# A change to a kernel

A Trainium2 kernel in Tile. Each change is traced through the code before it is run; then its result is given, and at the end why.

## The inputs

From the reference program:

~~~python
D_MODEL = 1024
BATCH = 1
SEQ = 256
DEPTH = 2
CHUNK = 64
N_A = DEPTH // 2
N_B = DEPTH - N_A
EPS = 1e-6
POOL_WINDOWS = (2, 4, 8, 16)
N_POOL = len(POOL_WINDOWS)
POOL_GD = D_MODEL // N_POOL
N_HEADS = 8
QK_NOPE = 128
QK_ROPE = 64
V_DIM = 128
Q_RANK = 384
KV_RANK = 256
ROPE_THETA = 10000.0
ATTN_SCALE = 1.0 / math.sqrt(QK_NOPE + QK_ROPE)
Q_BLOCK = 128
N_GROUPS = 4
EXPERTS_PER_GROUP = 8
N_EXPERTS = N_GROUPS * EXPERTS_PER_GROUP
TOP_K = 2
D_EXPERT = 512
ROW_BLOCK = 256
kernel_name = "yoco_pool_mla_hier_moe"
_drawn_inputs = setup_inputs
def setup_inputs(seed: int = 0) -> dict:
    key = jax.random.key(seed)
    ks = iter(jax.random.split(key, 32))
    f32 = jnp.float32
    def nrm(shape, fan_in):
        return jax.random.normal(next(ks), shape, f32) * (fan_in ** -0.5)
    def gain(shape):
        return 1.0 + 0.02 * jax.random.normal(next(ks), shape, f32)
    def small(shape, s=0.01):
        return s * jax.random.normal(next(ks), shape, f32)
    return {
        "x": jax.random.normal(next(ks), (BATCH, SEQ, D_MODEL), f32),
        "pool_norm": gain((N_A, D_MODEL)),
        "pool_w": nrm((N_A, N_POOL, POOL_GD, POOL_GD), POOL_GD),
        "pool_b": small((N_A, N_POOL, POOL_GD)),
        "pool_scale": gain((N_A, D_MODEL)),
        "kv_in_norm": gain((D_MODEL,)),
        "w_dkv": nrm((D_MODEL, KV_RANK + QK_ROPE), D_MODEL),
        "kv_norm": gain((KV_RANK,)),
        "w_uk": nrm((KV_RANK, N_HEADS * QK_NOPE), KV_RANK),
        "w_uv": nrm((KV_RANK, N_HEADS * V_DIM), KV_RANK),
        "attn_norm": gain((N_B, D_MODEL)),
        "wq_down": nrm((N_B, D_MODEL, Q_RANK), D_MODEL),
        "q_norm": gain((N_B, Q_RANK)),
        "wq_up": nrm((N_B, Q_RANK, N_HEADS * (QK_NOPE + QK_ROPE)), Q_RANK),
        "wo": nrm((N_B, N_HEADS * V_DIM, D_MODEL), N_HEADS * V_DIM),
        "ffn_norm": gain((DEPTH, D_MODEL)),
        "router_group_w": nrm((DEPTH, D_MODEL, N_GROUPS), D_MODEL),
        "router_group_b": small((DEPTH, N_GROUPS)),
        "router_expert_w": nrm((DEPTH, D_MODEL, N_EXPERTS), D_MODEL),
        "router_expert_b": small((DEPTH, N_EXPERTS)),
        "w_gate": nrm((DEPTH, N_EXPERTS, D_MODEL, D_EXPERT), D_MODEL),
        "w_up": nrm((DEPTH, N_EXPERTS, D_MODEL, D_EXPERT), D_MODEL),
        "w_down": nrm((DEPTH, N_EXPERTS, D_EXPERT, D_MODEL), D_EXPERT),
        "final_norm": gain((D_MODEL,)),
    }
def setup_inputs(seed=0):
    import zlib
    import numpy as np
    out = dict(_drawn_inputs(seed))
    spreads = {}
    factors = {'pool_b': 3.36,
     'kv_in_norm': 6.262,
     'kv_norm': 8.0,
     'attn_norm': 5.256,
     'q_norm': 8.0,
     'router_group_b': 8.0,
     'router_expert_b': 3.828,
     'final_norm': 2.904}
    for name, (base, spread) in spreads.items():
        noise = np.random.default_rng([zlib.crc32(name.encode()), seed]).standard_normal(out[name].shape)
        drawn = base * np.exp(spread * noise) if base else spread * noise
        out[name] = __import__('jax').numpy.asarray(drawn.astype(out[name].dtype))
    for name, factor in factors.items():
        out[name] = (out[name] * factor).astype(out[name].dtype)
    return out
~~~

## The kernel

This version passes the check below. Parts that the changes do not touch are left out, as marked.

~~~python
import math
from contextlib import ExitStack
import numpy as np
import concourse.bass as bass
import concourse.tile as tile
from concourse import mybir
from concourse.bass import ds
from concourse._compat import with_exitstack
F32 = mybir.dt.float32
BF16 = mybir.dt.bfloat16
F32R = mybir.dt.float32r
I32 = mybir.dt.int32
AF = mybir.ActivationFunctionType
OP = mybir.AluOpType
AX = mybir.AxisListType.X
P = 128
S = 256
D = 1024
DC = D // P
NH = 8
SCALE = 1.0 / math.sqrt(192.0)
EPS = 1e-6
WINDOWS = (2, 4, 8, 16)
NE = 32
CAP = 64
NPAIR = NE // 2
NB = 4
SLOTS = 22
NEG = -1e30
BIG = 1000.0
HIT = 1e30
WARM = (8, 5)
POOL_CHUNK = 0
MOE_CHUNK = (1, 1 + NPAIR * 12)
ATT_CHUNK = 1 + 2 * NPAIR * 12
NCHUNK = ATT_CHUNK + 11
C_POOLG, C_KVG, C_QG, C_CKVG, C_CQG, C_FFN, C_PB, C_PS, C_FN, C_COS, C_SIN, C_RW = \
    0, 8, 16, 24, 26, 29, 45, 53, 61, 69, 133, 197
C_END = C_RW + 2 * 288 + 4
@with_exitstack
def trunk(ctx: ExitStack, tc: tile.TileContext, x_d, w_d, small_d, rows_d, out_d):
    nc = tc.nc
    V, A, G, T = nc.vector, nc.scalar, nc.gpsimd, nc.tensor
    cst = ctx.enter_context(tc.tile_pool(name="cst", bufs=1))
    wk = ctx.enter_context(tc.tile_pool(name="wk", bufs=1))
    pp = ctx.enter_context(tc.tile_pool(name="pp", bufs=1, space=bass.MemoryType.PSUM))
    ctx.enter_context(tc.manual_schedule())
    PS_BUFS = {"g": 1, "u": 1, "t": 2, "c": 4}
    SB_BUFS = {"b4": 1, "b2": 4, "b1": 4}
    def ps(tag):
        return pp.tile([P, 512], F32, name="ps_" + tag, tag=tag, bufs=PS_BUFS[tag])
    def sb(shape, name, tag=None, bufs=1, dt=F32):
        return wk.tile(shape, dt, name=name, tag=tag or name, bufs=SB_BUFS.get(tag, bufs))
    x = cst.tile([P, 2, D], F32, name="x")
    for i in range(2):
        nc.sync.dma_start(x[:, i], x_d[i * P:(i + 1) * P])
    small = cst.tile([P, C_END], F32, name="small")
    nc.scalar.dma_start(small, small_d)
    rb = cst.tile([P, 2, 40], F32, name="rb")
    nc.scalar.dma_start(rb.rearrange("p l n -> p (l n)"),
                        bass.AP(tensor=rows_d.tensor, offset=rows_d.offset, ap=[[0, P], [1, 80]]))
    order = [POOL_CHUNK]
    order += list(range(MOE_CHUNK[0], MOE_CHUNK[0] + NPAIR * 12 - 12))
    order += [ATT_CHUNK]
    order += list(range(MOE_CHUNK[0] + NPAIR * 12 - 12, MOE_CHUNK[0] + NPAIR * 12))
# ... lines 66 to 70 left out
    def slot(dt=F32):
        return cst.tile([P, 2048], dt, name="slot", tag="slot", bufs=SLOTS)
# ... lines 73 to 81 left out
    def chunk(c):
        return where[c]
    def done(c, keep=False):
        del where[c]
        if keep:
            spare.append(c)
        else:
            load()
    def take(dt=F32):
        spare.pop()
        return slot(dt)
    def drop(n=1):
        spare.extend([None] * n)
    def give(n=1):
        del spare[:n]
        load(n)
# ... lines 98 to 100 left out
    G.iota(dif, pattern=[[1, P]], base=0, channel_multiplier=-1, allow_small_or_imprecise_dtypes=True)
# ... lines 102 to 105 left out
    G.iota(cnt, pattern=[[1, 16]], base=1, channel_multiplier=0, allow_small_or_imprecise_dtypes=True)
    slot_no = cst.tile([P, CAP], F32, name="slot_no")
    G.iota(slot_no, pattern=[[1, CAP]], base=int(BIG), channel_multiplier=0, allow_small_or_imprecise_dtypes=True)
    half = cst.tile([P, 2], F32, name="half")
    G.memset(half, -0.5)
    ident = cst.tile([P, P], F32, name="ident")
    V.tensor_scalar(ident, dif, 0.0, None, op0=OP.is_equal)
    tri = cst.tile([P, P], BF16, name="tri")
    V.tensor_scalar(tri, dif, 0.0, None, op0=OP.is_gt)
    ones_bf = cst.tile([P, P], BF16, name="ones_bf")
    V.memset(ones_bf, 1.0)
    zero_bf = cst.tile([P, P], BF16, name="zero_bf")
    V.memset(zero_bf, 0.0)
    match = cst.tile([P, 2, 8], F32, name="match")
    V.memset(match, 2 * HIT)
    def rsqrt(dst, src, scale):
        G.tensor_scalar(dst, src, scale, EPS, op0=OP.mult, op1=OP.add)
        G.tensor_tensor(dst, dst, half[:, 0:dst.shape[-1]], op=OP.pow)
    class Parts:
        def __init__(self, hi, lo):
            self.hi, self.lo = hi, lo
        def of(self, f):
            return Parts(f(self.hi), f(self.lo))
        def split(self, src):
            V.tensor_copy(self.hi, src)
            V.tensor_tensor(self.lo, src, self.hi.bitcast(F32), op=OP.subtract)
        def split_by(self, src, gains):
# ... lines 133 to 135 left out
            for f in n:
                V.scalar_tensor_tensor(self.lo[:, f], src[:, f], gains[:, f:f + 1], self.hi[:, f].bitcast(F32),
                                       op0=OP.mult, op1=OP.subtract)
    def product(o, a, b, start=True, stop=True):
        T.matmul(o, a.hi, b.hi, start=start, stop=False)
        T.matmul(o, a.hi, b.lo, start=False, stop=False)
        T.matmul(o, a.lo, b.hi, start=False, stop=stop)
    band = band_slot[:, 0:1536].rearrange("p (w t) -> p w t", w=4)
    rc = sb([P, 4, 16], "rc", "b1")
    ahead = sb([P, 384], "ahead", "b2")
    V.tensor_scalar(ahead, td, 0.0, BIG, op0=OP.is_lt, op1=OP.mult)
    V.tensor_add(ahead, ahead, td)
    for w, win in enumerate(WINDOWS):
        V.tensor_scalar(rc[:, w], cnt, float(win), 1.0 / win, op0=OP.min, op1=OP.mult)
        V.tensor_scalar(band[:, w], ahead, float(win), 1.0 / win, op0=OP.is_lt, op1=OP.mult)
    V.reciprocal(rc, rc)
    V.tensor_mul(band[:, :, 0:16], band[:, :, 0:16], rc)
    for o in (0, 256):
        V.tensor_sub(band[:, :, o:o + P], band[:, :, o:o + P], ident[:, None, :].to_broadcast([P, 4, P]))
    acc = sb([P, 2], "acc")
    rstd = sb([P, 2], "rstd_p")
    for i, (o, n) in enumerate(((0, 256), (256, 128))):
        junk = sb([P, D], "junk", "b4")
        A.activation(junk, x[:, i], AF.Square, accum_out=acc[:, i:i + 1])
        rsqrt(rstd[:, i:i + 1], acc[:, i:i + 1], 1.0 / D)
        V.tensor_scalar(band[:, :, o:o + n], band[:, :, o:o + n], rstd[:, i:i + 1], None, op0=OP.mult)
    def evac(k, dst, src):
        if k % 2:
            A.copy(dst, src)
        else:
            V.tensor_copy(dst, src)
    def by_row(col, dst):
        for hh in range(2):
# ... lines 169 to 174 left out
    bias_b, scale_b = by_row(C_PB, rows_slot[:, 0:D]), by_row(C_PS, rows_slot[:, D:])
    G.tensor_tensor(bias_b, bias_b, scale_b, op=OP.mult)
    pooled = pooled_slot.rearrange("p (c t) -> p c t", c=DC)
    for w in range(4):
        p = ps("c")
        for j in range(2):
            c = 2 * w + j
            T.matmul(p[:, j * 256:(j + 1) * 256], x[:, 0, c * P:(c + 1) * P], band[:, w, 0:256],
                     start=True, stop=False, skip_group_check=True)
            T.matmul(p[:, j * 256 + P:(j + 1) * 256], x[:, 1, c * P:(c + 1) * P], band[:, w, 256:384],
                     start=False, stop=True, skip_group_check=True)
        for j in range(2):
            c = 2 * w + j
            g = small[:, C_POOLG + c:C_POOLG + c + 1]
            if j:
                A.mul(pooled[:, c], p[:, j * 256:(j + 1) * 256], g)
            else:
                V.tensor_scalar(pooled[:, c], p[:, j * 256:(j + 1) * 256], g, None, op0=OP.mult)
    for l in range(2):
        w = small[:, C_RW + 288 * l:C_RW + 288 * (l + 1)].rearrange("p (k n) -> p k n", n=36)
        g = small[:, C_FFN + 8 * l:C_FFN + 8 * l + 8]
        G.tensor_tensor(w, w, g[:, :, None].to_broadcast([P, DC, 36]), op=OP.mult)
    G.memset(small[:, C_RW + 576:C_END], 0.0)
    pw = chunk(POOL_CHUNK)
    for i in range(2):
        G.tensor_tensor(x[:, i], x[:, i], bias_b, op=OP.add)
    for i in range(2):
        for hh in range(2):
            p = ps("c")
            for gg in range(2):
                for cb in range(2):
                    c = 4 * hh + 2 * gg + cb
                    T.matmul(p[:, gg * 256:(gg + 1) * 256], pooled[:, c, i * P:(i + 1) * P],
                             pw[:, c * 256:(c + 1) * 256], start=cb == 0, stop=cb == 1)
            tt = sb([P, 512], "tt", "b2")
            V.tensor_mul(tt, p, scale_b[:, hh * 512:(hh + 1) * 512])
            xx = x[:, i, hh * 512:(hh + 1) * 512]
            V.tensor_add(xx, xx, tt)
    load(3)
    done(POOL_CHUNK)
    class Route:
        pass
    def route_start(l):
        r = Route()
        r.l = l
        r.rstd = sb([P, 2], f"rstd{l}")
        r.lg = sb([P, 2, 40], "lg")
        r.g8 = sb([P, 2, 8], "g8")
        r.e8 = sb([P, 2, 8], "e8")
        r.el = sb([P, 2, NE], "el")
        r.mb = sb([P, 2, NE], "mb", dt=BF16)
        r.gw = sb([P, 2, NE], "gw")
        r.pos = sb([P, 2, NE], "pos")
        return r
    def warm(n):
        p = ps("u")
        for _ in range(n):
            T.matmul(p, zero_bf, zero_bf[:, 0:1].to_broadcast([P, 512]), start=True, stop=True)
    def route_half(r, i, hh):
        if hh == 0:
            r.acc = sb([P, 2], "accf", bufs=2)
            r.xT = sb([P, 2, 512], "xT", "b4")
        A.activation(r.xT[:, hh], x[:, i, hh * 512:(hh + 1) * 512], AF.Square, accum_out=r.acc[:, hh:hh + 1])
        p = ps("t")
        for k in range(4):
            kk = 4 * hh + k
            T.transpose(p[:, k * P:(k + 1) * P], x[:, i, kk * P:(kk + 1) * P], ident)
        V.tensor_copy(r.xT[:, hh], p)
    def route_block(r, i):
        l = r.l
        V.tensor_add(r.acc[:, 0:1], r.acc[:, 0:1], r.acc[:, 1:2])
        rsqrt(r.rstd[:, i:i + 1], r.acc[:, 0:1], 1.0 / D)
        yield
        p = ps("t")
        for k in range(DC):
            c = C_RW + 288 * l + 36 * k
            T.matmul(p[:, 0:40], r.xT[:, k // 4, k % 4 * P:(k % 4 + 1) * P], small[:, c:c + 40], start=k == 0, stop=k == DC - 1)
        yield
        lg, g8, e8, el = r.lg[:, i], r.g8[:, i], r.e8[:, i], r.el[:, i]
        V.scalar_tensor_tensor(lg, p[:, 0:40], r.rstd[:, i:i + 1], rb[:, l], op0=OP.mult, op1=OP.add)
        V.max(g8, lg[:, 32:40])
        V.tensor_copy(match[:, 0, 0:1], g8[:, 0:1])
        t8 = sb([P, 8], "t8", bufs=2)
        V.match_replace(t8, match[:, 0], lg[:, 32:40], HIT)
        V.tensor_scalar(t8[:, 0:4], t8[:, 0:4], HIT, NEG, op0=OP.is_lt, op1=OP.mult)
        V.tensor_tensor(el.rearrange("p (g e) -> p g e", e=8), lg[:, 0:32].rearrange("p (g e) -> p g e", e=8),
                        t8[:, 0:4, None].to_broadcast([P, 4, 8]), op=OP.add)
        V.max(e8, el)
        V.tensor_copy(match[:, 1, 0:2], e8[:, 0:2])
        t32 = sb([P, NE], "t32")
        V.match_replace(t32, match[:, 1], el, HIT)
        V.tensor_scalar(r.mb[:, i], t32, HIT, None, op0=OP.is_ge)
        gates(r, i)
        yield
    def gates(r, i):
        nm = sb([P, 2], "nm", bufs=2)
        V.tensor_scalar(nm[:, 0:1], r.e8[:, i, 0:1], -1.0, None, op0=OP.mult)
        V.tensor_scalar(nm[:, 1:2], r.g8[:, i, 0:1], -1.0, None, op0=OP.mult)
        ex = sb([P, NE], "ex")
        A.activation(ex, r.el[:, i], AF.Exp, bias=nm[:, 0:1])
        eg = sb([P, 8], "eg", bufs=2)
        sm = sb([P, 2], "smg", bufs=2)
        A.activation(eg, r.lg[:, i, 32:40], AF.Exp, bias=nm[:, 1:2], accum_out=sm[:, 0:1])
        V.scalar_tensor_tensor(ex, ex, 1.0, r.mb[:, i], op0=OP.mult, op1=OP.mult, accum_out=sm[:, 1:2])
        V.tensor_mul(sm[:, 0:1], sm[:, 0:1], sm[:, 1:2])
        V.reciprocal(sm[:, 0:1], sm[:, 0:1])
        V.tensor_scalar(r.gw[:, i], ex, sm[:, 0:1], None, op0=OP.mult)
    def route_end(r):
        r.acc = [ps("c") for _ in range(NB)]
        for p in r.acc:
            T.matmul(p, zero_bf, zero_bf[:, 0:1].to_broadcast([P, 512]), start=True, stop=False, skip_group_check=True)
        warm(WARM[0])
        mb = r.mb
        p = ps("t")
        T.matmul(p[:, 0:NE], tri, mb[:, 0], start=True, stop=True)
        T.matmul(p[:, NE:2 * NE], ones_bf, mb[:, 0], start=True, stop=False)
        T.matmul(p[:, NE:2 * NE], tri, mb[:, 1], start=False, stop=True)
        T.matmul(p[:, 2 * NE:3 * NE], ones_bf, mb[:, 0], start=True, stop=False)
        T.matmul(p[:, 2 * NE:3 * NE], ones_bf, mb[:, 1], start=False, stop=True)
        V.scalar_tensor_tensor(r.pos, mb, BIG, p[:, 0:2 * NE].rearrange("p (i e) -> p i e", i=2),
                               op0=OP.mult, op1=OP.add)
        r.first = prepare(r, 0)
        most = sb([P, 1], "most")
        V.tensor_reduce(most, p[:, 2 * NE:3 * NE], axis=AX, op=OP.max)
        r.flag = sb([P, 1], "flag", dt=I32)
        V.tensor_scalar(r.flag, most, float(CAP), None, op0=OP.is_gt)
        r.go = r.el
        V.scalar_tensor_tensor(r.go, r.pos, BIG + CAP, r.gw, op0=OP.is_ge, op1=OP.mult)
        warm(WARM[1])
        for hh in range(2):
            gather(r, r.first, hh)
        nm = sb([P, 1], "silu")
        A.activation(nm, half[:, 0:1], AF.Silu)
    def prepare(r, q):
        h = Route()
        h.sel = sb([P, 2, 2, CAP], "sel", "b1")
        for i in range(2):
            for e in range(2):
                V.tensor_scalar(h.sel[:, i, e], slot_no, r.pos[:, i, 2 * q + e:2 * q + e + 1], r.rstd[:, i:i + 1],
                                op0=OP.is_equal, op1=OP.mult)
        h.pg = sb([P, 2, 2, CAP], "pg", "b1")
        for i in range(2):
            for e in range(2):
                G.tensor_scalar(h.pg[:, i, e], slot_no, r.pos[:, i, 2 * q + e:2 * q + e + 1],
                                r.gw[:, i, 2 * q + e:2 * q + e + 1], op0=OP.is_equal, op1=OP.mult)
        return h
    def gather(r, h, hh):
        if hh == 0:
            h.xg = sb([P, DC, P], "xg", "b4")
        p = ps("t")
        for k in range(4):
            kk = 4 * hh + k
            for i in range(2):
                T.matmul(p[:, k * P:(k + 1) * P], x[:, i, kk * P:(kk + 1) * P],
                         h.sel[:, i].rearrange("p e c -> p (e c)"), start=i == 0, stop=i == 1)
        g = small[:, C_FFN + 8 * r.l + 4 * hh:C_FFN + 8 * r.l + 4 * hh + 4]
        V.tensor_tensor(h.xg[:, 4 * hh:4 * hh + 4], p.rearrange("p (k s) -> p k s", s=P),
                        g[:, :, None].to_broadcast([P, 4, P]), op=OP.mult)
    def by_expert(c, n):
        return [(f, e) for e in range(2) for f in range(n)] if c in halved else \
            [(f, e) for f in range(n) for e in range(2)]
    def experts(r, before_last=None, during=None):
        l = r.l
        nxt = r.first
        overflow(r)
        pend = None
        for q in range(NPAIR):
            base = MOE_CHUNK[l] + 12 * q
            last = q == NPAIR - 1
            xg, pg = nxt.xg, nxt.pg
            g, u = ps("g"), ps("u")
            for k in range(DC):
                w = chunk(base + k)
                for n, e in by_expert(base + k, 2):
                    T.matmul((g, u)[n][e * CAP:(e + 1) * CAP], xg[:, k, e * CAP:(e + 1) * CAP],
                             w[:, e * 1024 + n * 512:e * 1024 + n * 512 + 512], start=k == 0, stop=k == DC - 1)
                done(base + k, keep=l == 0 and (q == NPAIR - 2 or last and k == 0))
                if k == 0 and pend:
                    pend()
                if k == 0 and not last:
                    nxt = prepare(r, q + 1)
            sg = sb([P, 512], "sg", "b2")
            A.activation(sg, g, AF.Silu)
            V.tensor_mul(sg, sg, u)
            if not last:
                gather(r, nxt, 0)
            pt = ps("g")
            for f in range(4):
                T.transpose(pt[:, f * P:(f + 1) * P], sg[:, f * P:(f + 1) * P], ident)
            hT = sb([P, 4, P], "hT", "b2")
            for n in range(2):
                evac(n + last, hT[:, 2 * n:2 * n + 2].rearrange("p f s -> p (f s)"), pt[:, n * 256:(n + 1) * 256])
            pt = ps("u")
            for i in range(2):
                T.transpose(pt[:, i * P:(i + 1) * P], pg[:, i].rearrange("p e c -> p (e c)"), ident)
            pgT = sb([P, 2, P], "pgT", "b1")
            A.copy(pgT.rearrange("p i t -> p (i t)"), pt[:, 0:256])
            if not last:
                gather(r, nxt, 1)
            ys = []
            def scatter(c, ys=ys, pgT=pgT, last=last):
                for i in range(2):
                    T.matmul(r.acc[c][:, i * 256:(i + 1) * 256], pgT[:, i], ys[c], start=False, stop=last,
                             skip_group_check=True)
                if last:
                    xx = x[:, :, c * 256:(c + 1) * 256]
                    V.tensor_add(xx, xx, r.acc[c].rearrange("p (i n) -> p i n", i=2))
            for c in range(NB):
                w = chunk(base + 8 + c)
                p = ps("t")
                for f, e in by_expert(base + 8 + c, 4):
                    T.matmul(p[e * CAP:(e + 1) * CAP, 0:256], hT[:, f, e * CAP:(e + 1) * CAP],
                             w[:, e * 1024 + f * 256:e * 1024 + f * 256 + 256], start=f == 0, stop=f == 3)
                done(base + 8 + c)
                y = sb([P, 256], "y", "b1")
                A.copy(y, p[:, 0:256])
                ys.append(y)
                if c:
                    scatter(c - 1)
                if last and during:
                    during(c)
            if last:
                scatter(NB - 1)
                for c in range(NB, NB + 4):
                    during(c)
            else:
                pend = lambda scatter=scatter: scatter(NB - 1)
            if q == NPAIR - 2 and before_last:
                before_last()
    def overflow(r):
        l = r.l
        v = nc.values_load(r.flag[0:1, 0:1], min_val=0, max_val=1)
        diag, hks = sb([P, 2, P], "diag", "b1"), sb([P, 2, P], "hks", "b1")
        w, hs, hT = (sb([P, 512], n, "b2") for n in ("wov", "hso", "hTo"))
        gate = sb([P, 2, 2], "gate")
        g, u, pt = ps("g"), ps("u"), ps("t")
        with tc.If(v > 0):
            for i in range(2):
                V.tensor_scalar(diag[:, i], ident, r.rstd[:, i:i + 1], None, op0=OP.mult)
            with tc.For_i(0, NPAIR, 1) as q:
                V.tensor_copy(gate, r.go[:, :, ds(q * 2, 2)])
                def weights(k, e, n):
                    o = e * 1024 + n * 512
                    G.dma_start(w, w_d[ds(MOE_CHUNK[l] + k + q * 12, 1), :, o:o + 512].rearrange("o p n -> (o p) n"))
                for e in range(2):
                    for i in range(2):
                        for k in range(DC):
                            T.matmul(pt[:, 0:P], x[:, i, k * P:(k + 1) * P], diag[:, i], start=True, stop=True)
                            hk = hks[:, k % 2]
                            V.tensor_scalar(hk, pt[:, 0:P], small[:, C_FFN + 8 * l + k:C_FFN + 8 * l + k + 1], None,
                                            op0=OP.mult)
                            for n, p in enumerate((g, u)):
                                weights(k, e, n)
                                T.matmul(p, hk, w, start=k == 0, stop=k == DC - 1)
                        A.activation(hs, g, AF.Silu)
                        V.scalar_tensor_tensor(hs, hs, gate[:, i, e:e + 1], u, op0=OP.mult, op1=OP.mult)
                        for f in range(4):
                            T.transpose(pt[:, f * P:(f + 1) * P], hs[:, f * P:(f + 1) * P], ident)
                        A.copy(hT, pt)
                        for c in range(NB):
                            for f in range(4):
                                if f % 2 == 0:
                                    weights(8 + c, e, f // 2)
                                T.matmul(r.acc[c][:, i * 256:(i + 1) * 256], hT[:, f * P:(f + 1) * P],
                                         w[:, f % 2 * 256:(f % 2 + 1) * 256], start=False, stop=False, skip_group_check=True)
    aw = [ATT_CHUNK + n for n in range(11)]
    parts = {}
    def cut(n, o, m):
        return parts[n].of(lambda w: w[:, o:o + m])
    def dkv(k):
        return cut(k // 4, k % 4 * 320, 320)
    def qdn(k):
        return cut(k // 2, 1280 + k % 2 * 384, 384) if k < 4 else cut(2, (k - 4) * 384, 384)
# ... lines 448 to 482 left out
    att = Route()
    def project(c):
# ... lines 485 to 492 left out
        if 0 <= b < NB:
            for i in range(2):
                junk = sb([P, 256], "junka", "b1")
                A.activation(junk, x[:, i, b * 256:(b + 1) * 256], AF.Square, accum_out=att.acc[:, i, b:b + 1])
            p = ps("t")
            for j in range(2):
                for i in range(2):
                    k = 2 * b + j
                    T.transpose(p[:, (2 * i + j) * P:(2 * i + j + 1) * P], x[:, i, k * P:(k + 1) * P], ident)
            att.xT.of(lambda w: w[:, :, 2 * b:2 * b + 2]).split(p.rearrange("p (i j t) -> p i j t", i=2, j=2))
            if b == NB - 1:
                att.rstd, att.r2 = sb([P, 2], "rstd_a"), sb([P, 2], "r2")
                acc = sb([P, 2, 1], "acca2")
                V.tensor_reduce(acc, att.acc, axis=AX, op=OP.add)
                rsqrt(att.rstd, acc[:, :, 0], 1.0 / D)
                V.tensor_mul(att.r2, att.rstd, att.rstd)
# ... lines 509 to 523 left out
    def down(banks, w, n, ks):
        for k in ks:
            for i in range(2):
                product(banks[i][:, 0:n], att.xT.of(lambda t: t[:, i, k]), w(k), start=k == 0, stop=k == DC - 1)
    def latent(src, n, name, junk=None):
        ss = sb([P, 2], "ss" + name)
        for i in range(2):
            A.activation(junk[i] if junk else sb([P, n], "junk" + name, "b1"), src[i][:, 0:n], AF.Square, accum_out=ss[:, i:i + 1])
# ... lines 532 to 535 left out
    def attention():
        cos = small[:, C_COS:C_COS + 64].rearrange("p (i r) -> p i r", i=2)
        sin = small[:, C_SIN:C_SIN + 64].rearrange("p (i r) -> p i r", i=2)
        rstd, r2 = att.rstd, att.r2
# ... lines 540 to 610 left out
        V.tensor_scalar(sq, sq, SCALE, None, op0=OP.mult)
# ... lines 612 to 686 left out
        def out_proj(b, banks, then={}):
            for hh in range(2):
                for h in range(NH):
                    product(banks[hh], oT[h // 4].of(lambda w: w[:, h % 4]), wo(h, hh), start=h == 0, stop=h == NH - 1)
                    if b and h % 4 == 3:
                        drop(2)
                        give(2)
                    if (hh, h) in then:
                        then[hh, h]()
                xx = x[:, b, hh * 512:(hh + 1) * 512]
                V.tensor_add(xx, xx, banks[hh])
        def values(i, hh, n):
            p = ps("t")
            for f in range(2):
                product(p, cT.of(lambda w: w[:, f, i * P:(i + 1) * P]),
                        uv(f).of(lambda w: w[:, hh * 512:(hh + 1) * 512]), start=f == 0, stop=f == 1)
            evac(n, v[:, i, hh * 512:(hh + 1) * 512], p)
        s0 = [ps("g"), ps("u")]
# ... lines 705 to 725 left out
        for hh in range(2):
# ... lines 727 to 745 left out
        route_half(r, 0, 0)
        route_half(r, 0, 1)
        stages = route_block(r, 0)
        out_proj(1, [ps("c"), ps("c")], {(0, 0): lambda: next(stages), (0, 1): lambda: next(stages),
                                         (0, 3): lambda: next(stages), (1, 2): lambda: route_half(r, 1, 0)})
        route_half(r, 1, 1)
        list(route_block(r, 1))
        route_end(r)
        return r
    fin = Route()
    def final_gain():
        fin.g = by_row(C_FN, slot()[:, 0:D])
        fin.acc = sb([P, 2, NB], "acca")
    def finish(c):
        b = c - 1
        if 0 <= b < NB:
            for i in range(2):
                xx = x[:, i, b * 256:(b + 1) * 256]
                if b == NB - 1 and i == 0:
                    junk = sb([P, 256], "junkv", "b1")
                    V.scalar_tensor_tensor(junk, xx, 1.0, xx, op0=OP.mult, op1=OP.mult, accum_out=fin.acc[:, i, b:b + 1])
                else:
                    junk = sb([P, 256], "junka", "b1")
                    A.activation(junk, xx, AF.Square, accum_out=fin.acc[:, i, b:b + 1])
                if (b, i) < (NB - 2, 1):
                    G.tensor_tensor(xx, xx, fin.g[:, b * 256:(b + 1) * 256], op=OP.mult)
    r = route_start(0)
    for i in range(2):
        route_half(r, i, 0)
        route_half(r, i, 1)
        list(route_block(r, i))
    route_end(r)
    experts(r, fold_gains, project)
    r = attention()
    experts(r, final_gain, finish)
    rstd = sb([P, 2], "rstd_o")
    acc = sb([P, 2, 1], "acca2")
    V.tensor_reduce(acc, fin.acc, axis=AX, op=OP.add)
    rsqrt(rstd, acc[:, :, 0], 1.0 / D)
    for i, c in ((0, 768), (1, 512)):
        V.tensor_mul(x[:, i, c:], x[:, i, c:], fin.g[:, c:])
    for i in range(2):
        if i:
            A.mul(x[:, i], x[:, i], rstd[:, i:i + 1])
        else:
            V.tensor_scalar(x[:, i], x[:, i], rstd[:, i:i + 1], None, op0=OP.mult)
        (nc.scalar if i else nc.sync).dma_start(out_d[i * P:(i + 1) * P], x[:, i])
def rows_by(w, n=P):
    return w.reshape(-1, n, w.shape[-1]).transpose(1, 0, 2)
def packed(v):
    w = np.empty((NCHUNK, P, 2048), np.float32)
    w[POOL_CHUNK] = rows_by(v["pool_w"][0].reshape(D, 256)).reshape(P, 2048)
    for l in range(2):
        c = w[MOE_CHUNK[l]:MOE_CHUNK[l] + NPAIR * 12].reshape(NPAIR, 12, P, 2, 2, 512)
        for n, name in enumerate(("w_gate", "w_up")):
            c[:, 0:8, :, :, n] = v[name][l].reshape(NPAIR, 2, 8, P, 512).transpose(0, 2, 3, 1, 4)
        d = w[MOE_CHUNK[l]:MOE_CHUNK[l] + NPAIR * 12].reshape(NPAIR, 12, P, 2, 4, 256)
        d[:, 8:12] = v["w_down"][l].reshape(NPAIR, 2, 4, P, NB, 256).transpose(0, 4, 3, 1, 2, 5)
    a = w[ATT_CHUNK:]
    dkv, qdn = rows_by(v["w_dkv"]), rows_by(v["wq_down"][0])
    up = rows_by(v["wq_up"][0]).reshape(P, 3, NH, 192)
    nope, rope = up[..., :128].reshape(P, 3, 1024), up[..., 128:].reshape(P, 3, 512)
    for n in range(2):
        a[n, :, 0:1280] = dkv[:, 4 * n:4 * n + 4].reshape(P, 1280)
        a[n, :, 1280:2048] = qdn[:, 2 * n:2 * n + 2].reshape(P, 768)
    a[2, :, 0:1536] = qdn[:, 4:8].reshape(P, 1536)
    a[2, :, 1536:2048] = rope[:, 2]
    a[3] = rows_by(v["w_uk"]).reshape(P, 2048)
    a[4] = rows_by(v["w_uv"]).reshape(P, 2048)
    a[5] = nope[:, 0:2].reshape(P, 2048)
    a[6, :, 0:1024] = nope[:, 2]
    a[6, :, 1024:2048] = rope[:, 0:2].reshape(P, 1024)
    a[7:11] = rows_by(v["wo"][0]).reshape(P, 2, 4, 2, 512).transpose(3, 1, 0, 2, 4).reshape(4, P, 2048)
    return w
def packed_small(v):
    s = np.empty((P, C_END), np.float32)
    for c, name, n in ((C_POOLG, "pool_norm", 8), (C_KVG, "kv_in_norm", 8), (C_QG, "attn_norm", 8),
                       (C_CKVG, "kv_norm", 2), (C_CQG, "q_norm", 3), (C_FFN, "ffn_norm", 16),
                       (C_PB, "pool_b", 8), (C_PS, "pool_scale", 8), (C_FN, "final_norm", 8)):
        s[:, c:c + n] = v[name].reshape(n, P).T
    s[:, C_END - 4:] = 0
    r = np.empty((P, 2, 8, 36), np.float32)
    r[..., 32:36] = v["router_group_w"].reshape(2, 8, P, 4).transpose(2, 0, 1, 3)
    r[..., 0:32] = v["router_expert_w"].reshape(2, 8, P, 32).transpose(2, 0, 1, 3)
    s[:, C_RW:C_RW + 576] = r.reshape(P, 576)
    inv = np.float32(10000.0) ** (-np.arange(32, dtype=np.float32) / np.float32(32))
    ang = np.arange(S, dtype=np.float32)[:, None] * inv[None, :]
    for c, t in ((C_COS, np.cos(ang)), (C_SIN, np.sin(ang))):
        s[:, c:c + 64] = t.reshape(2, P, 32).transpose(1, 0, 2).reshape(P, 64)
    rows = np.full((1, 80), NEG, np.float32)
    b = rows[0].reshape(2, 40)
    b[:, 32:36] = v["router_group_b"]
    b[:, 0:32] = v["router_expert_b"]
    return s, rows
def kernel(**inputs):
    import concourse.bacc as bacc
    from concourse.bass_utils import run_bass_kernel_spmd
    v = {k: np.asarray(a) for k, a in inputs.items()}
    small, rows = packed_small(v)
    arrays = {"x_in": np.ascontiguousarray(v["x"].reshape(S, D)), "w_in": packed(v), "small_in": small, "rows_in": rows}
    nc = bacc.Bacc("TRN2", target_bir_lowering=False, num_devices=1)
    args = [nc.dram_tensor(n, a.shape, F32, kind="ExternalInput").ap() for n, a in arrays.items()]
    out = nc.dram_tensor("out", (S, D), F32, kind="ExternalOutput").ap()
    with tile.TileContext(nc) as tc:
        trunk(tc, *args, out)
    r = run_bass_kernel_spmd(nc, [arrays], core_ids=[0])
    return r.results[0]["out"].reshape(1, S, D)
~~~

## The check

Each version is built for the chip and then run in the instruction-level simulator with its race detector on. The run must end, and the outputs must be finite and agree with the reference within bounds. A version can fail by a data race, a semaphore race, a deadlock, NaN or inf, wrong values, a read of memory that it has not written, or a refusal by the build. The simulator fills memory that was never written with NaN and refuses most reads of bytes that still belong to an earlier tile. Tile gives a tile its slot at its first write; tiles of one tag take their slots in the order in which the code first writes them, while other ready work may be reordered; a deadlock over slots is found when the kernel is built.

## Change 1, to the kernel above

~~~diff
--- before.py
+++ after.py
@@ -24,12 +24,13 @@
 NE = 32
 CAP = 64
 NPAIR = NE // 2
+NQUAD = NE // 4
 NB = 4
 SLOTS = 22
 NEG = -1e30
 BIG = 1000.0
 HIT = 1e30
-WARM = (8, 5)
+WARM = (4, 5)
 POOL_CHUNK = 0
 MOE_CHUNK = (1, 1 + NPAIR * 12)
 ATT_CHUNK = 1 + 2 * NPAIR * 12
@@ -46,14 +47,20 @@
     pp = ctx.enter_context(tc.tile_pool(name="pp", bufs=1, space=bass.MemoryType.PSUM))
     ctx.enter_context(tc.manual_schedule())
     PS_BUFS = {"g": 1, "u": 1, "t": 2, "c": 4}
-    SB_BUFS = {"b4": 1, "b2": 4, "b1": 4}
+    SB_BUFS = {"b4": 2, "b2": 4, "b1": 2}
     def ps(tag):
         return pp.tile([P, 512], F32, name="ps_" + tag, tag=tag, bufs=PS_BUFS[tag])
     def sb(shape, name, tag=None, bufs=1, dt=F32):
         return wk.tile(shape, dt, name=name, tag=tag or name, bufs=SB_BUFS.get(tag, bufs))
-    x = cst.tile([P, 2, D], F32, name="x")
+    def tokens(name, dt=F32):
+        return cst.tile([P, 512], dt, name=name, tag="x", bufs=5)
+    xs = [[tokens("x") for _ in range(2)] for _ in range(2)]
+    def x(i, a, n):
+        return xs[i][a // 512][:, a % 512:a % 512 + n]
     for i in range(2):
-        nc.sync.dma_start(x[:, i], x_d[i * P:(i + 1) * P])
+        for hh in range(2):
+            nc.sync.dma_start(xs[i][hh], x_d[i * P:(i + 1) * P, hh * 512:(hh + 1) * 512])
+    xh = cst.tile([P, 2, D], F32R, name="xh")
     small = cst.tile([P, C_END], F32, name="small")
     nc.scalar.dma_start(small, small_d)
     rb = cst.tile([P, 2, 40], F32, name="rb")
@@ -152,12 +159,14 @@
     V.tensor_mul(band[:, :, 0:16], band[:, :, 0:16], rc)
     for o in (0, 256):
         V.tensor_sub(band[:, :, o:o + P], band[:, :, o:o + P], ident[:, None, :].to_broadcast([P, 4, P]))
-    acc = sb([P, 2], "acc")
+    acc = sb([P, 2, 2], "acc")
     rstd = sb([P, 2], "rstd_p")
     for i, (o, n) in enumerate(((0, 256), (256, 128))):
-        junk = sb([P, D], "junk", "b4")
-        A.activation(junk, x[:, i], AF.Square, accum_out=acc[:, i:i + 1])
-        rsqrt(rstd[:, i:i + 1], acc[:, i:i + 1], 1.0 / D)
+        for hh in range(2):
+            junk = sb([P, 512], "junk", "b4")
+            A.activation(junk, xs[i][hh], AF.Square, accum_out=acc[:, hh, i:i + 1])
+        V.tensor_add(acc[:, 0, i:i + 1], acc[:, 0, i:i + 1], acc[:, 1, i:i + 1])
+        rsqrt(rstd[:, i:i + 1], acc[:, 0, i:i + 1], 1.0 / D)
         V.tensor_scalar(band[:, :, o:o + n], band[:, :, o:o + n], rstd[:, i:i + 1], None, op0=OP.mult)
     def evac(k, dst, src):
         if k % 2:
@@ -179,9 +188,9 @@
         p = ps("c")
         for j in range(2):
             c = 2 * w + j
-            T.matmul(p[:, j * 256:(j + 1) * 256], x[:, 0, c * P:(c + 1) * P], band[:, w, 0:256],
+            T.matmul(p[:, j * 256:(j + 1) * 256], x(0, c * P, P), band[:, w, 0:256],
                      start=True, stop=False, skip_group_check=True)
-            T.matmul(p[:, j * 256 + P:(j + 1) * 256], x[:, 1, c * P:(c + 1) * P], band[:, w, 256:384],
+            T.matmul(p[:, j * 256 + P:(j + 1) * 256], x(1, c * P, P), band[:, w, 256:384],
                      start=False, stop=True, skip_group_check=True)
         for j in range(2):
             c = 2 * w + j
@@ -197,7 +206,8 @@
     G.memset(small[:, C_RW + 576:C_END], 0.0)
     pw = chunk(POOL_CHUNK)
     for i in range(2):
-        G.tensor_tensor(x[:, i], x[:, i], bias_b, op=OP.add)
+        for hh in range(2):
+            G.tensor_tensor(xs[i][hh], xs[i][hh], bias_b[:, hh * 512:(hh + 1) * 512], op=OP.add)
     for i in range(2):
         for hh in range(2):
             p = ps("c")
@@ -208,7 +218,7 @@
                              pw[:, c * 256:(c + 1) * 256], start=cb == 0, stop=cb == 1)
             tt = sb([P, 512], "tt", "b2")
             V.tensor_mul(tt, p, scale_b[:, hh * 512:(hh + 1) * 512])
-            xx = x[:, i, hh * 512:(hh + 1) * 512]
+            xx = xs[i][hh]
             V.tensor_add(xx, xx, tt)
     load(3)
     done(POOL_CHUNK)
@@ -217,6 +227,7 @@
     def route_start(l):
         r = Route()
         r.l = l
+        r.ss, r.xT = [None] * 2, [None] * 2
         r.rstd = sb([P, 2], f"rstd{l}")
         r.lg = sb([P, 2, 40], "lg")
         r.g8 = sb([P, 2, 8], "g8")
@@ -225,6 +236,7 @@
         r.mb = sb([P, 2, NE], "mb", dt=BF16)
         r.gw = sb([P, 2, NE], "gw")
         r.pos = sb([P, 2, NE], "pos")
+        r.acc = [ps("c") for _ in range(NB)]
         return r
     def warm(n):
         p = ps("u")
@@ -232,23 +244,28 @@
             T.matmul(p, zero_bf, zero_bf[:, 0:1].to_broadcast([P, 512]), start=True, stop=True)
     def route_half(r, i, hh):
         if hh == 0:
-            r.acc = sb([P, 2], "accf", bufs=2)
-            r.xT = sb([P, 2, 512], "xT", "b4")
-        A.activation(r.xT[:, hh], x[:, i, hh * 512:(hh + 1) * 512], AF.Square, accum_out=r.acc[:, hh:hh + 1])
+            r.ss[i] = sb([P, 2], "accf", bufs=2)
+            r.xT[i] = sb([P, 2, 512], "xT", "b4")
+        A.activation(r.xT[i][:, hh], xs[i][hh], AF.Square, accum_out=r.ss[i][:, hh:hh + 1])
         p = ps("t")
         for k in range(4):
             kk = 4 * hh + k
-            T.transpose(p[:, k * P:(k + 1) * P], x[:, i, kk * P:(kk + 1) * P], ident)
-        V.tensor_copy(r.xT[:, hh], p)
+            T.transpose(p[:, k * P:(k + 1) * P], x(i, kk * P, P), ident)
+        V.tensor_copy(r.xT[i][:, hh], p)
     def route_block(r, i):
         l = r.l
-        V.tensor_add(r.acc[:, 0:1], r.acc[:, 0:1], r.acc[:, 1:2])
-        rsqrt(r.rstd[:, i:i + 1], r.acc[:, 0:1], 1.0 / D)
+        V.tensor_add(r.ss[i][:, 0:1], r.ss[i][:, 0:1], r.ss[i][:, 1:2])
+        rsqrt(r.rstd[:, i:i + 1], r.ss[i][:, 0:1], 1.0 / D)
+        for c in range(NB):
+            T.matmul(r.acc[c][:, i * 256:(i + 1) * 256], ident, x(i, c * 256, 256),
+                     start=i == 0, stop=False, skip_group_check=True)
+        for hh in range(2):
+            A.mul(xh[:, i, hh * 512:(hh + 1) * 512], xs[i][hh], r.rstd[:, i:i + 1])
         yield
         p = ps("t")
         for k in range(DC):
             c = C_RW + 288 * l + 36 * k
-            T.matmul(p[:, 0:40], r.xT[:, k // 4, k % 4 * P:(k % 4 + 1) * P], small[:, c:c + 40], start=k == 0, stop=k == DC - 1)
+            T.matmul(p[:, 0:40], r.xT[i][:, k // 4, k % 4 * P:(k % 4 + 1) * P], small[:, c:c + 40], start=k == 0, stop=k == DC - 1)
         yield
         lg, g8, e8, el = r.lg[:, i], r.g8[:, i], r.e8[:, i], r.el[:, i]
         V.scalar_tensor_tensor(lg, p[:, 0:40], r.rstd[:, i:i + 1], rb[:, l], op0=OP.mult, op1=OP.add)
@@ -264,6 +281,11 @@
         t32 = sb([P, NE], "t32")
         V.match_replace(t32, match[:, 1], el, HIT)
         V.tensor_scalar(r.mb[:, i], t32, HIT, None, op0=OP.is_ge)
+        for hh in range(2):
+            xx = xs[i][hh]
+            G.tensor_scalar(xx, xx, r.rstd[:, i:i + 1], None, op0=OP.mult)
+            xs[i][hh] = tokens("xl", F32R)
+            G.tensor_tensor(xs[i][hh], xx, xh[:, i, hh * 512:(hh + 1) * 512].bitcast(F32), op=OP.subtract)
         gates(r, i)
         yield
     def gates(r, i):
@@ -280,9 +302,6 @@
         V.reciprocal(sm[:, 0:1], sm[:, 0:1])
         V.tensor_scalar(r.gw[:, i], ex, sm[:, 0:1], None, op0=OP.mult)
     def route_end(r):
-        r.acc = [ps("c") for _ in range(NB)]
-        for p in r.acc:
-            T.matmul(p, zero_bf, zero_bf[:, 0:1].to_broadcast([P, 512]), start=True, stop=False, skip_group_check=True)
         warm(WARM[0])
         mb = r.mb
         p = ps("t")
@@ -307,33 +326,47 @@
         A.activation(nm, half[:, 0:1], AF.Silu)
     def prepare(r, q):
         h = Route()
-        h.sel = sb([P, 2, 2, CAP], "sel", "b1")
+        h.sel = sb([P, 2, 4 * CAP], "sel", dt=F32R)
         for i in range(2):
-            for e in range(2):
-                V.tensor_scalar(h.sel[:, i, e], slot_no, r.pos[:, i, 2 * q + e:2 * q + e + 1], r.rstd[:, i:i + 1],
-                                op0=OP.is_equal, op1=OP.mult)
-        h.pg = sb([P, 2, 2, CAP], "pg", "b1")
-        for i in range(2):
-            for e in range(2):
-                G.tensor_scalar(h.pg[:, i, e], slot_no, r.pos[:, i, 2 * q + e:2 * q + e + 1],
-                                r.gw[:, i, 2 * q + e:2 * q + e + 1], op0=OP.is_equal, op1=OP.mult)
+            V.tensor_tensor(h.sel[:, i].rearrange("p (e c) -> p e c", e=4), slot_no[:, None, :].to_broadcast([P, 4, CAP]),
+                            r.pos[:, i, 4 * q:4 * q + 4, None].to_broadcast([P, 4, CAP]), op=OP.is_equal)
+        h.xg = [None, None]
         return h
+    def upper_x(i, a, n):
+        return xh[:, i, a:a + n]
     def gather(r, h, hh):
-        if hh == 0:
-            h.xg = sb([P, DC, P], "xg", "b4")
+        h.xg[hh] = sb([P, 4, 4 * CAP], "xg", "b4")
+        for m in range(2):
+            p = ps("t")
+            for k in range(2):
+                kk = 4 * hh + 2 * m + k
+                o = p[:, k * 256:(k + 1) * 256]
+                at = [(w, i) for w in (upper_x, x) for i in range(2)]
+                for n, (w, i) in enumerate(at):
+                    T.matmul(o, w(i, kk * P, P), h.sel[:, i], start=n == 0, stop=n == 3)
+            c = C_FFN + 8 * r.l + 4 * hh + 2 * m
+            V.tensor_tensor(h.xg[hh][:, 2 * m:2 * m + 2], p.rearrange("p (k s) -> p k s", k=2),
+                            small[:, c:c + 2, None].to_broadcast([P, 2, 4 * CAP]), op=OP.mult)
+    def gate_slots(r, h, q):
         p = ps("t")
-        for k in range(4):
-            kk = 4 * hh + k
+        for e in range(4):
             for i in range(2):
-                T.matmul(p[:, k * P:(k + 1) * P], x[:, i, kk * P:(kk + 1) * P],
-                         h.sel[:, i].rearrange("p e c -> p (e c)"), start=i == 0, stop=i == 1)
-        g = small[:, C_FFN + 8 * r.l + 4 * hh:C_FFN + 8 * r.l + 4 * hh + 4]
-        V.tensor_tensor(h.xg[:, 4 * hh:4 * hh + 4], p.rearrange("p (k s) -> p k s", s=P),
-                        g[:, :, None].to_broadcast([P, 4, P]), op=OP.mult)
+                T.matmul(p[e % 2 * CAP:(e % 2 + 1) * CAP, e // 2:e // 2 + 1],
+                         h.sel[:, i, e * CAP:(e + 1) * CAP].bitcast(F32), r.gw[:, i, 4 * q + e:4 * q + e + 1],
+                         start=i == 0, stop=i == 1, skip_group_check=True)
+        h.gate = sb([P, 2], "gates", bufs=2)
+        A.copy(h.gate, p[:, 0:2])
+    def turn_slots(h):
+        p = ps("t")
+        for j in range(2):
+            for i in range(2):
+                T.transpose(p[:, (2 * j + i) * P:(2 * j + i + 1) * P], h.sel[:, i, j * P:(j + 1) * P].bitcast(F32), ident)
+        h.selT = sb([P, 2, 2, P], "selT", dt=F32R)
+        A.copy(h.selT.rearrange("p j i t -> p (j i t)"), p)
     def by_expert(c, n):
         return [(f, e) for e in range(2) for f in range(n)] if c in halved else \
             [(f, e) for f in range(n) for e in range(2)]
-    def experts(r, before_last=None, during=None):
+    def experts(r, before_last, during):
         l = r.l
         nxt = r.first
         overflow(r)
@@ -341,22 +374,29 @@
         for q in range(NPAIR):
             base = MOE_CHUNK[l] + 12 * q
             last = q == NPAIR - 1
-            xg, pg = nxt.xg, nxt.pg
+            j = q % 2
+            if j == 0:
+                h = nxt
+            s0 = 2 * j * CAP
             g, u = ps("g"), ps("u")
             for k in range(DC):
                 w = chunk(base + k)
                 for n, e in by_expert(base + k, 2):
-                    T.matmul((g, u)[n][e * CAP:(e + 1) * CAP], xg[:, k, e * CAP:(e + 1) * CAP],
+                    T.matmul((g, u)[n][e * CAP:(e + 1) * CAP], h.xg[k // 4][:, k % 4, s0 + e * CAP:s0 + (e + 1) * CAP],
                              w[:, e * 1024 + n * 512:e * 1024 + n * 512 + 512], start=k == 0, stop=k == DC - 1)
                 done(base + k, keep=l == 0 and (q == NPAIR - 2 or last and k == 0))
-                if k == 0 and pend:
-                    pend()
-                if k == 0 and not last:
-                    nxt = prepare(r, q + 1)
+                if k == 0 and j == 0:
+                    gate_slots(r, h, q // 2)
+                if k == 0 and j == 1 and not last:
+                    nxt = prepare(r, q // 2 + 1)
             sg = sb([P, 512], "sg", "b2")
             A.activation(sg, g, AF.Silu)
-            V.tensor_mul(sg, sg, u)
-            if not last:
+            V.scalar_tensor_tensor(sg, sg, h.gate[:, j:j + 1], u, op0=OP.mult, op1=OP.mult)
+            if pend:
+                pend()
+            if j == 0:
+                turn_slots(h)
+            elif not last:
                 gather(r, nxt, 0)
             pt = ps("g")
             for f in range(4):
@@ -364,21 +404,17 @@
             hT = sb([P, 4, P], "hT", "b2")
             for n in range(2):
                 evac(n + last, hT[:, 2 * n:2 * n + 2].rearrange("p f s -> p (f s)"), pt[:, n * 256:(n + 1) * 256])
-            pt = ps("u")
-            for i in range(2):
-                T.transpose(pt[:, i * P:(i + 1) * P], pg[:, i].rearrange("p e c -> p (e c)"), ident)
-            pgT = sb([P, 2, P], "pgT", "b1")
-            A.copy(pgT.rearrange("p i t -> p (i t)"), pt[:, 0:256])
-            if not last:
+            if j == 1 and not last:
                 gather(r, nxt, 1)
             ys = []
-            def scatter(c, ys=ys, pgT=pgT, last=last):
+            def scatter(c, ys=ys, selT=h.selT[:, j], last=last):
                 for i in range(2):
-                    T.matmul(r.acc[c][:, i * 256:(i + 1) * 256], pgT[:, i], ys[c], start=False, stop=last,
-                             skip_group_check=True)
+                    for n in range(2):
+                        T.matmul(r.acc[c][:, i * 256:(i + 1) * 256], selT[:, i], ys[c][:, n], start=False,
+                                 stop=last and n == 1, skip_group_check=True)
                 if last:
-                    xx = x[:, :, c * 256:(c + 1) * 256]
-                    V.tensor_add(xx, xx, r.acc[c].rearrange("p (i n) -> p i n", i=2))
+                    for i in range(2):
+                        evac(c + i, x(i, c * 256, 256), r.acc[c][:, i * 256:(i + 1) * 256])
             for c in range(NB):
                 w = chunk(base + 8 + c)
                 p = ps("t")
@@ -386,12 +422,13 @@
                     T.matmul(p[e * CAP:(e + 1) * CAP, 0:256], hT[:, f, e * CAP:(e + 1) * CAP],
                              w[:, e * 1024 + f * 256:e * 1024 + f * 256 + 256], start=f == 0, stop=f == 3)
                 done(base + 8 + c)
-                y = sb([P, 256], "y", "b1")
-                A.copy(y, p[:, 0:256])
+                y = sb([P, 2, 256], "y", "b2", dt=F32R)
+                A.copy(y[:, 0], p[:, 0:256])
+                V.tensor_tensor(y[:, 1], p[:, 0:256], y[:, 0].bitcast(F32), op=OP.subtract)
                 ys.append(y)
                 if c:
                     scatter(c - 1)
-                if last and during:
+                if last:
                     during(c)
             if last:
                 scatter(NB - 1)
@@ -399,27 +436,28 @@
                     during(c)
             else:
                 pend = lambda scatter=scatter: scatter(NB - 1)
-            if q == NPAIR - 2 and before_last:
+            if q == NPAIR - 2:
+                for i in range(2):
+                    xs[i] = [tokens("x") for _ in range(2)]
                 before_last()
     def overflow(r):
         l = r.l
         v = nc.values_load(r.flag[0:1, 0:1], min_val=0, max_val=1)
-        diag, hks = sb([P, 2, P], "diag", "b1"), sb([P, 2, P], "hks", "b1")
+        hks = sb([P, 2, P], "hks", "b1")
         w, hs, hT = (sb([P, 512], n, "b2") for n in ("wov", "hso", "hTo"))
         gate = sb([P, 2, 2], "gate")
         g, u, pt = ps("g"), ps("u"), ps("t")
         with tc.If(v > 0):
-            for i in range(2):
-                V.tensor_scalar(diag[:, i], ident, r.rstd[:, i:i + 1], None, op0=OP.mult)
             with tc.For_i(0, NPAIR, 1) as q:
                 V.tensor_copy(gate, r.go[:, :, ds(q * 2, 2)])
                 def weights(k, e, n):
                     o = e * 1024 + n * 512
-                    G.dma_start(w, w_d[ds(MOE_CHUNK[l] + k + q * 12, 1), :, o:o + 512].rearrange("o p n -> (o p) n"))
+                    nc.sync.dma_start(w, w_d[ds(MOE_CHUNK[l] + k + q * 12, 1), :, o:o + 512].rearrange("o p n -> (o p) n"))
                 for e in range(2):
                     for i in range(2):
                         for k in range(DC):
-                            T.matmul(pt[:, 0:P], x[:, i, k * P:(k + 1) * P], diag[:, i], start=True, stop=True)
+                            for t in (upper_x, x):
+                                T.matmul(pt[:, 0:P], t(i, k * P, P).bitcast(F32), ident, start=t is upper_x, stop=t is x)
                             hk = hks[:, k % 2]
                             V.tensor_scalar(hk, pt[:, 0:P], small[:, C_FFN + 8 * l + k:C_FFN + 8 * l + k + 1], None,
                                             op0=OP.mult)
@@ -493,12 +531,12 @@
         if 0 <= b < NB:
             for i in range(2):
                 junk = sb([P, 256], "junka", "b1")
-                A.activation(junk, x[:, i, b * 256:(b + 1) * 256], AF.Square, accum_out=att.acc[:, i, b:b + 1])
+                A.activation(junk, x(i, b * 256, 256), AF.Square, accum_out=att.acc[:, i, b:b + 1])
             p = ps("t")
             for j in range(2):
                 for i in range(2):
                     k = 2 * b + j
-                    T.transpose(p[:, (2 * i + j) * P:(2 * i + j + 1) * P], x[:, i, k * P:(k + 1) * P], ident)
+                    T.transpose(p[:, (2 * i + j) * P:(2 * i + j + 1) * P], x(i, k * P, P), ident)
             att.xT.of(lambda w: w[:, :, 2 * b:2 * b + 2]).split(p.rearrange("p (i j t) -> p i j t", i=2, j=2))
             if b == NB - 1:
                 att.rstd, att.r2 = sb([P, 2], "rstd_a"), sb([P, 2], "r2")
@@ -693,7 +731,7 @@
                         give(2)
                     if (hh, h) in then:
                         then[hh, h]()
-                xx = x[:, b, hh * 512:(hh + 1) * 512]
+                xx = xs[b][hh]
                 V.tensor_add(xx, xx, banks[hh])
         def values(i, hh, n):
             p = ps("t")
@@ -746,7 +784,7 @@
         route_half(r, 0, 0)
         route_half(r, 0, 1)
         stages = route_block(r, 0)
-        out_proj(1, [ps("c"), ps("c")], {(0, 0): lambda: next(stages), (0, 1): lambda: next(stages),
+        out_proj(1, [ps("g"), ps("u")], {(0, 0): lambda: next(stages), (0, 1): lambda: next(stages),
                                          (0, 3): lambda: next(stages), (1, 2): lambda: route_half(r, 1, 0)})
         route_half(r, 1, 1)
         list(route_block(r, 1))
@@ -760,7 +798,7 @@
         b = c - 1
         if 0 <= b < NB:
             for i in range(2):
-                xx = x[:, i, b * 256:(b + 1) * 256]
+                xx = x(i, b * 256, 256)
                 if b == NB - 1 and i == 0:
                     junk = sb([P, 256], "junkv", "b1")
                     V.scalar_tensor_tensor(junk, xx, 1.0, xx, op0=OP.mult, op1=OP.mult, accum_out=fin.acc[:, i, b:b + 1])
@@ -773,7 +811,10 @@
     for i in range(2):
         route_half(r, i, 0)
         route_half(r, i, 1)
-        list(route_block(r, i))
+    stages = [route_block(r, i) for i in range(2)]
+    for _ in range(3):
+        for stage in stages:
+            next(stage)
     route_end(r)
     experts(r, fold_gains, project)
     r = attention()
@@ -783,13 +824,15 @@
     V.tensor_reduce(acc, fin.acc, axis=AX, op=OP.add)
     rsqrt(rstd, acc[:, :, 0], 1.0 / D)
     for i, c in ((0, 768), (1, 512)):
-        V.tensor_mul(x[:, i, c:], x[:, i, c:], fin.g[:, c:])
+        V.tensor_mul(x(i, c, D - c), x(i, c, D - c), fin.g[:, c:])
     for i in range(2):
-        if i:
-            A.mul(x[:, i], x[:, i], rstd[:, i:i + 1])
-        else:
-            V.tensor_scalar(x[:, i], x[:, i], rstd[:, i:i + 1], None, op0=OP.mult)
-        (nc.scalar if i else nc.sync).dma_start(out_d[i * P:(i + 1) * P], x[:, i])
+        for hh in range(2):
+            xx = xs[i][hh]
+            if i:
+                A.mul(xx, xx, rstd[:, i:i + 1])
+            else:
+                V.tensor_scalar(xx, xx, rstd[:, i:i + 1], None, op0=OP.mult)
+            (nc.scalar if i else nc.sync).dma_start(out_d[i * P:(i + 1) * P, hh * 512:(hh + 1) * 512], xx)
 def rows_by(w, n=P):
     return w.reshape(-1, n, w.shape[-1]).transpose(1, 0, 2)
 def packed(v):
@@ -843,7 +886,7 @@
     v = {k: np.asarray(a) for k, a in inputs.items()}
     small, rows = packed_small(v)
     arrays = {"x_in": np.ascontiguousarray(v["x"].reshape(S, D)), "w_in": packed(v), "small_in": small, "rows_in": rows}
-    nc = bacc.Bacc("TRN2", target_bir_lowering=False, num_devices=1)
+    nc = bacc.Bacc("TRN2", target_bir_lowering=False, num_devices=1, dynamic_dma_scratch_size=16)
     args = [nc.dram_tensor(n, a.shape, F32, kind="ExternalInput").ap() for n, a in arrays.items()]
     out = nc.dram_tensor("out", (S, D), F32, kind="ExternalOutput").ap()
     with tile.TileContext(nc) as tc:
~~~

### Trace

1. Hunks in order.
- Constants: `NQUAD` unused; `WARM` (4, 5).
- Pools: `b4` 1 to 2, `b1` 4 to 2; `x` becomes four [P,512] tiles, tag "x", 5 bufs; new `xh` F32R [P,2,1024].
- Pool phase: half-row squares, `x(i,a,n)` reads, bias per half.
- Routing: `r.ss`, `r.xT` per i; `r.acc` (4 "c" banks) made in `route_start`, seeded by `ident`; `xh` and "xl" tiles written.
- `prepare`: quads, `sel` F32R; `gather`, `gate_slots`, `turn_slots`; `pg`, `pgT` removed.
- `experts`: j = q % 2, `y` hi/lo in b2, evac to new x tiles.
- `overflow`: sync DMA, `diag` removed.
- Projection: `out_proj(1)` on "g","u"; interleaved stages; tail by halves; scratch size 16.

2. Seeding of the accumulator. i=0 runs `T.matmul(r.acc[c][:, 0:256], ident, ..., start=True)`; i=1 writes columns 256:512 with start=False. Is anything stale added? The Trainium skill's PSUM page says that `first_mm` clears the whole 2 KiB bank over the written quadrants, and that a later write without it overwrites where the bit is clear. M=128 covers all four quadrants, so i=1 overwrites. Later scatters add on set bits. The bank starts as the residual x, and the final `evac` copies rather than adds, so x counts once.

3. Slots of tag "x". Four x tiles are held and the fifth slot is free. The first "xl" takes slot 5. Its `G.tensor_tensor` is the last reader of the old xs[0][0], which then releases; the second "xl" takes that slot, and so on through four. Is the old x read afterwards? Transposes, `ident` matmuls and `A.mul` into `xh` all come before the in-place `G.tensor_scalar` in stage 3, and the tile dependencies order it behind them. At the end of q=14, `xs` is replaced with four new tiles. The last gathers ran in q=13, so no x read lands between q=14 and the evacuation. The first evacuation at q=15 takes the free slot; the next takes a released xl.

4. Partial writes: tile xs[0][0] gets columns 0:256 at c=0 and 256:512 at c=1. `project`/`finish` block b is read after `scatter(b)`, since `scatter(c - 1)` precedes `during(c)`. For `finish`, b=c-1 is printed; `project`'s definition of b is left out and is not guessed at.

5. Stages in layer 0. Both halves of both i run first: xT[0] and xT[1] hold the two b4 slots of 4 KiB. Stage 2 for i=0 and i=1 each takes a "t" bank: two live, two exist. Stage 3 reads them in order. Three `next` calls match three yields. xT readers end at stage 2, before `gather` writes xg[0] and xg[1] in b4.

6. Layer 1 and "c" banks. Does anything take "c" once the four are seeded? The first `next(stages)` is at (0,0) of `out_proj(1)`, whose banks are now "g" and "u". `route_half` and `route_block` take "t". `warm` takes "u" in `route_end`, after the add that reads it. An early tile() call holds no slot. Earlier "c" users in the omitted lines precede the seeding.

7. Selection. `slot_no` is 1000..1063; `pos` is 1000+rank for chosen tokens. `sel[:, i]` is [P,256] with column e*64+c. In `gather`, k=0,1 fill columns 0:256 and 256:512 of one bank; four matmuls per group, both operands F32R, xh written by `A.mul` and xl by G, both typed F32R. xh+xl is x*rstd to near fp32. The gain slice has 2 columns for 2 blocks. Indices: hh=1, m=1, k=1 gives kk=7.

8. Gates. `gate_slots` writes e=0..3 to partitions 0:64 or 64:128, column e//2. Start for e=2 clears bits of quadrants 0 and 1, but e=0's two-matmul group is complete and data stays. All 128 rows × 2 columns are written before `A.copy`. `h.gate[:, j:j + 1]` matches experts 2j, 2j+1. The STT has one PSUM input, u; legal.

9. Single-buffered `sel`, `selT`. q=0: gate_slots, then turn_slots. q=1: prepare writes the new sel after those readers. q=1's pending scatter is called at q=2 before `turn_slots(h)` writes selT, and holds the old view through its default argument. Column (2j+i)*128 agrees with `p j i t`. q=15 has no prepare and scatters block 3 directly.

10. xg in q=1: nxt.xg[0] is first written after all eight k steps read both old halves. b2's four slots: sg, hT, y0, y1; y2 takes sg's, released after the transposes; y3 takes y0's after scatter(0). At q+1, sg takes a released y slot while y3 waits for `pend`, which comes after sg; no cycle. Does the move to b2 starve an omitted `project` tile? At most three are live in the printed c loop, one remains; the omitted lines are not guessed at. b1 falls to two: printed users are short-lived junk, hks, rc. Omitted attention users of b1 cannot be judged.

11. Y split: y[:,0] rounded by A, y[:,1] the remainder by V from the same bank. Both engines read bank p, but V also waits on y[:,0]. Evac of r.acc[c] puts i=0 and i=1 on different engines in one bank; the PSUM page makes overlap an error, and Tile serializes same-bank pairs of two engines.

12. Overflow. `x` there means xl; `.bitcast(F32)` of upper and lower times ident sums to the scaled transpose, so no diag is needed. It runs before `xs` is replaced. The weights DMA is a plain F32 copy, legal on sync.

13. Space, since the kernel sits near the limit: x +2 KiB, xh +8, b4 +4, b1 −2 (1 KiB printed users), sel +2, selT +2: +16 KiB (16384 bytes), plus small `gates`. Scratch falls from 16384 to 16 bytes, returning about 16368. The prior free margin is not formable: some tiles are omitted. Printed DMAs no longer use G; `load` is left out.

14. Tail. `finish` multiplies b=0,1 both i and (2,0); the rest is i=0 from 768 and i=1 from 512, each inside one half tile. Matches `(0, 768), (1, 512)`.

15. Forecast: no printed line yields a fault. The riskiest new access is the start=False seed of columns 256:512, closed by `start=i==0` clearing the whole bank. Remaining doubt is in space and in omitted b1 users.

Verdict before the run: it passes the check (chance of passing: 77 in 100).

### Result

The version passed the check. It also gave the right result on a Trainium2 chip.

## Why change 1 passed

A near version was refused by the build:

~~~text
ValueError: I-319: Engine Pool is invalid for TensorScalarPtr instruction. Must be DVE. A scalar_tensor_tensor runs only on the Vector engine (DVE), and the compiler refuses the program. Use nc.vector.scalar_tensor_tensor
  line 871, in kernel: trunk(tc, *args, out)
  line 797, in trunk: list(route_block(r, i))
  line 275, in route_block: G.scalar_tensor_tensor(xl[:, i], x[:, i], r.rstd[:, i:i + 1], xh[:, i].bitcast(F32),
~~~

From that version to this one (the hunks that bear on the fault; 17 others are left out):

~~~diff
--- before.py
+++ after.py
@@ -48,14 +48,18 @@
     ctx.enter_context(tc.manual_schedule())
     PS_BUFS = {"g": 1, "u": 1, "t": 2, "c": 4}
-    SB_BUFS = {"b4": 2, "b2": 5, "b1": 2}
+    SB_BUFS = {"b4": 2, "b2": 4, "b1": 2}
     def ps(tag):
         return pp.tile([P, 512], F32, name="ps_" + tag, tag=tag, bufs=PS_BUFS[tag])
     def sb(shape, name, tag=None, bufs=1, dt=F32):
         return wk.tile(shape, dt, name=name, tag=tag or name, bufs=SB_BUFS.get(tag, bufs))
-    x = cst.tile([P, 2, D], F32, name="x")
+    def tokens(name, dt=F32):
+        return cst.tile([P, 512], dt, name=name, tag="x", bufs=5)
+    xs = [[tokens("x") for _ in range(2)] for _ in range(2)]
+    def x(i, a, n):
+        return xs[i][a // 512][:, a % 512:a % 512 + n]
     for i in range(2):
-        nc.sync.dma_start(x[:, i], x_d[i * P:(i + 1) * P])
+        for hh in range(2):
+            nc.sync.dma_start(xs[i][hh], x_d[i * P:(i + 1) * P, hh * 512:(hh + 1) * 512])
     xh = cst.tile([P, 2, D], F32R, name="xh")
-    xl = x.bitcast(F32R)
     small = cst.tile([P, C_END], F32, name="small")
     nc.scalar.dma_start(small, small_d)
@@ -237,25 +245,26 @@
     def route_half(r, i, hh):
         if hh == 0:
-            r.ss = sb([P, 2], "accf", bufs=2)
-            r.xT = sb([P, 2, 512], "xT", "b4")
-        A.activation(r.xT[:, hh], x[:, i, hh * 512:(hh + 1) * 512], AF.Square, accum_out=r.ss[:, hh:hh + 1])
+            r.ss[i] = sb([P, 2], "accf", bufs=2)
+            r.xT[i] = sb([P, 2, 512], "xT", "b4")
+        A.activation(r.xT[i][:, hh], xs[i][hh], AF.Square, accum_out=r.ss[i][:, hh:hh + 1])
         p = ps("t")
         for k in range(4):
             kk = 4 * hh + k
-            T.transpose(p[:, k * P:(k + 1) * P], x[:, i, kk * P:(kk + 1) * P], ident)
-        V.tensor_copy(r.xT[:, hh], p)
+            T.transpose(p[:, k * P:(k + 1) * P], x(i, kk * P, P), ident)
+        V.tensor_copy(r.xT[i][:, hh], p)
     def route_block(r, i):
         l = r.l
-        V.tensor_add(r.ss[:, 0:1], r.ss[:, 0:1], r.ss[:, 1:2])
-        rsqrt(r.rstd[:, i:i + 1], r.ss[:, 0:1], 1.0 / D)
+        V.tensor_add(r.ss[i][:, 0:1], r.ss[i][:, 0:1], r.ss[i][:, 1:2])
+        rsqrt(r.rstd[:, i:i + 1], r.ss[i][:, 0:1], 1.0 / D)
         for c in range(NB):
-            T.matmul(r.acc[c][:, i * 256:(i + 1) * 256], ident, x[:, i, c * 256:(c + 1) * 256],
-                     start=True, stop=False, skip_group_check=True)
-        A.mul(xh[:, i], x[:, i], r.rstd[:, i:i + 1])
+            T.matmul(r.acc[c][:, i * 256:(i + 1) * 256], ident, x(i, c * 256, 256),
+                     start=i == 0, stop=False, skip_group_check=True)
+        for hh in range(2):
+            A.mul(xh[:, i, hh * 512:(hh + 1) * 512], xs[i][hh], r.rstd[:, i:i + 1])
         yield
         p = ps("t")
         for k in range(DC):
             c = C_RW + 288 * l + 36 * k
-            T.matmul(p[:, 0:40], r.xT[:, k // 4, k % 4 * P:(k % 4 + 1) * P], small[:, c:c + 40], start=k == 0, stop=k == DC - 1)
+            T.matmul(p[:, 0:40], r.xT[i][:, k // 4, k % 4 * P:(k % 4 + 1) * P], small[:, c:c + 40], start=k == 0, stop=k == DC - 1)
         yield
         lg, g8, e8, el = r.lg[:, i], r.g8[:, i], r.e8[:, i], r.el[:, i]
@@ -273,6 +282,9 @@
         V.match_replace(t32, match[:, 1], el, HIT)
         V.tensor_scalar(r.mb[:, i], t32, HIT, None, op0=OP.is_ge)
-        G.scalar_tensor_tensor(xl[:, i], x[:, i], r.rstd[:, i:i + 1], xh[:, i].bitcast(F32),
-                               op0=OP.mult, op1=OP.subtract)
+        for hh in range(2):
+            xx = xs[i][hh]
+            G.tensor_scalar(xx, xx, r.rstd[:, i:i + 1], None, op0=OP.mult)
+            xs[i][hh] = tokens("xl", F32R)
+            G.tensor_tensor(xs[i][hh], xx, xh[:, i, hh * 512:(hh + 1) * 512].bitcast(F32), op=OP.subtract)
         gates(r, i)
         yield
~~~

The easiest place to break was the in-place low part of the normalized tokens. The near version computed it with one `G.scalar_tensor_tensor(xl[:, i], x[:, i], ...)`. The build refused that: the message says "A scalar_tensor_tensor runs only on the Vector engine (DVE)". This rule comes from the message. The passing version keeps the work on Pool with two simpler instructions, `G.tensor_scalar(xx, xx, r.rstd[:, i:i + 1], None, op0=OP.mult)` and `G.tensor_tensor(..., op=OP.subtract)`, both accepted. The result goes to an F32R tile, `tokens("xl", F32R)`, in the fifth slot of tag "x"; each old half then releases its slot to the next.

The seed of the accumulators was a second risk. The near version wrote both halves of each `r.acc[c]` bank with `start=True`. By the Trainium skill's page on PSUM, `first_mm` clears the bits of the whole 2 KiB bank on the written quadrants, so the i=1 seed would have left columns 0:256 clear, and the first scatter there would have overwritten the residual. The build stopped first, so this is not run. Now `start=i == 0` clears once, the i=1 seed overwrites its clear columns, and later scatters add to both halves.

The trace in hindsight. Step 2 carried most of the forecast: it derived the single clear and the later adds correctly. Step 3 closed the five slots of tag "x". Step 7 noted that the low part is written by G, but never asked whether the instruction is legal on Pool, which is the one point the near run exposes. The 16384 bytes of step 13 recount correctly: 2 + 8 + 4 − 2 + 2 + 2 KiB, against 16368 returned by the scratch. The result settles that the whole fits, and that the omitted users of "b1" and "b2" do not deadlock. Steps 4, 6, 10 and 13 left points to omitted lines; step 6 assumed that the earlier "c" users there precede the seeding. The trace named no second fault.

To carry over. When elementwise work is put on Pool, check that each instruction form is allowed there, scalar_tensor_tensor being Vector only. When two halves of one PSUM bank are seeded for later accumulation over the same quadrants, check that only the first matmul there has start set.
